# A change to a kernel

A Trainium2 kernel in raw Bass. Each change is traced through the code before it is run; then its result is given, and at the end why.

## The inputs

From the reference program:

~~~python
D_MODEL = 1024
BATCH = 1
SEQ = 256
DEPTH = 4
DEC_BATCH = 8
DEC_SEQ = 1
PAST_LEN = 1024
PAGE_SIZE = 128
N_MIXERS = 3
N_A = (DEPTH + 2) // 3
N_B = (DEPTH + 1) // 3
N_C = DEPTH // 3
EPS = 1e-6
F32 = jnp.float32
M_DINNER = 2 * D_MODEL
M_HEADDIM = 64
M_HEADS = M_DINNER // M_HEADDIM
M_GROUPS = 4
M_DSTATE = 128
M_CONV = 4
M_GN = M_GROUPS * M_DSTATE
M_CONV_DIM = M_DINNER + 2 * M_GN
M_PROJ = M_DINNER + M_CONV_DIM + M_HEADS
M_CHUNK = 128
N_HEADS = 16
HEAD_DIM = D_MODEL // N_HEADS
KV_HEADS = 4
HPG = N_HEADS // KV_HEADS
KV_DIM = KV_HEADS * HEAD_DIM
CMP_BLOCK = 32
CMP_STRIDE = 16
SEL_BLOCK = 64
SEL_TOPK = 16
WINDOW = 512
SEL_QBLK = 32
WIN_QBLK = 128
NSA_PROJ = N_HEADS * HEAD_DIM + 6 * KV_DIM + 3 * N_HEADS
SCALE = HEAD_DIM ** -0.5
REL_BUCKETS = 32
REL_MAX_DIST = 128
H_DK = 128
H_HEADS = D_MODEL // H_DK
H_DV = D_MODEL // H_HEADS
H_CHUNK = 32
MOE_GROUPS = 4
MOE_EPG = 4
MOE_EXPERTS = MOE_GROUPS * MOE_EPG
MOE_TOPK = 2
MOE_FF = 512
~~~

The reference program's inputs, by name, type and shape:

~~~text
x_prompt: float32 [1, 256, 1024]
x_sample: float32 [8, 1, 1024]
state_ssm: float32 [2, 8, 32, 64, 128]
state_conv: float32 [2, 8, 3, 3072]
cache_kv_cmp: float32 [1, 80, 128, 2, 4, 64]
cache_kv_sel: float32 [1, 80, 128, 2, 4, 64]
cache_kv_win: float32 [1, 8, 512, 2, 4, 64]
state_hgrn: float32 [1, 8, 8, 128, 128]
page_table: int32 [8, 8]
norm_g: float32 [4, 2, 1024]
rel_table: float32 [32, 16]
m_w_in: float32 [2, 1024, 5152]
m_conv_w: float32 [2, 4, 3072]
m_conv_b: float32 [2, 3072]
m_dt_bias: float32 [2, 32]
m_a_log: float32 [2, 32]
m_d: float32 [2, 32]
m_norm_g: float32 [2, 2048]
m_w_out: float32 [2, 2048, 1024]
n_w_in: float32 [1, 1024, 2608]
n_q_g: float32 [1, 64]
n_k_g: float32 [1, 3, 64]
n_cmp_pe: float32 [1, 2, 32, 64]
n_cmp_w1: float32 [1, 2, 2048, 64]
n_cmp_w2: float32 [1, 2, 64, 64]
n_w_out: float32 [1, 1024, 1024]
h_w_in: float32 [1, 1024, 4096]
h_lb: float32 [4, 1024]
h_norm_g: float32 [1, 128]
h_w_out: float32 [1, 1024, 1024]
moe_w_rg: float32 [4, 1024, 4]
moe_b_rg: float32 [4, 4]
moe_w_re: float32 [4, 1024, 16]
moe_b_re: float32 [4, 16]
moe_w1: float32 [4, 16, 1024, 512]
moe_w3: float32 [4, 16, 1024, 512]
moe_w2: float32 [4, 16, 512, 1024]
~~~

## The kernel

This version passes the check below. Parts that the changes do not touch are left out, as marked.

~~~python
from contextlib import ExitStack, contextmanager
import numpy as np
import concourse.bass as bass
from concourse import mybir
ALU = mybir.AluOpType
ACT = mybir.ActivationFunctionType
AX = mybir.AxisListType
F32 = mybir.dt.float32
I32 = mybir.dt.int32
U32 = mybir.dt.uint32
D = 1024
LP = 256
NB = 8
T = LP + NB
KT = D // 128
# ... lines 16 to 30 left out
HH = 8
# ... lines 32 to 48 left out
def constants():
# ... lines 50 to 52 left out
    c["ones"] = np.ones((128, 128))
# ... lines 54 to 74 left out
    c["one_of"] = (np.arange(33)[None, :] == 1) * np.ones((128, 1))
# ... lines 76 to 128 left out
        self.bank = [ctx.enter_context(nc.psum_tensor(f"bank{i}", [128, 512], F32)) for i in range(8)]
# ... lines 130 to 160 left out
        self.core = core
# ... lines 162 to 181 left out
def build(nc, I, O):
    with ExitStack() as ctx:
        core = Core(nc, ctx)
        sb, count, bank = core.sb, core.count, core.bank
# ... lines 186 to 201 left out
        ident, ones = cst("ident"), cst("ones")
# ... lines 203 to 256 left out
        def first_norm():
            with ExitStack() as st:
                sq, rs = sb("f_sq", [128, KT, T], ctx=st), sb("f_rs", [128, T], ctx=st)
                with core.block() as block:
# ... lines 261 to 271 left out
                    def _(pe):
                        for c in range(KT):
                            pe.wait_ge(*act_done.at(c + 1))
                            mm = nc.tensor.matmul(bank[0][:, 0:T], ones, sq[:, c], start=(c == 0), stop=(c == KT - 1))
# ... lines 276 to 286 left out
        def route(layer, t, square):
            a = (layer * KT + t) * 20
            nc.tensor.matmul(bank[5][0:32, 0:T], w_rt[:, a:a + 32], uT[:, t], start=(t == 0), stop=(t == KT - 1), skip_group_check=True)
            return nc.tensor.matmul(bank[5][32:33, 0:T], ones[:, 0:1], square, start=(t == 0), stop=(t == KT - 1), skip_group_check=True)
# ... lines 291 to 294 left out
        env = dict(nc=nc, core=core, I=I, O=O, W=W, cst=cst, par=par, xT=xT, uT=uT, eps=eps, w_dt=w_dt, w_gl=w_gl,
                   w_rt=w_rt, scratch=scratch, linker=linker,
                   ident=ident, ones=ones, gain_x=gain_x, route=route,
# ... lines 298 to 316 left out
def ssd_layer(env, count, j, layer):
    (nc, core, I, O, W, cst, par, xT, uT, eps, scratch, linker, ident, ones, w_dt) = (
        env[k] for k in ("nc", "core", "I", "O", "W", "cst", "par", "xT", "uT", "eps", "scratch", "linker", "ident", "ones", "w_dt"))
    bank = core.bank
# ... lines 321 to 362 left out
    with ExitStack() as st:
# ... lines 364 to 398 left out
        with core.block() as block:
# ... lines 400 to 502 left out
            def _(pe):
# ... lines 504 to 598 left out
                def sums(g):
                    pe.wait_ge(*square_done.at(g + 1))
                    for k in range(4):
                        mm = nc.tensor.matmul(bank[7][32 * k:32 * k + 32, 0:T], ones[:, 0:32], zT[:, 4 * g + k], start=(g == 0), stop=(g == NG - 1))
                    if g == NG - 1:
                        mm.then_inc(*sums_made.one())
                def spread_sums():
                    pe.wait_ge(*sums_kept.at(1))
                    nc.tensor.matmul(bank[7][:, 0:T], ones, part[0], start=True, stop=True).then_inc(*sums_spread.one())
# ... lines 608 to 784 left out
            def _(dve):
# ... lines 786 to 886 left out
                for c in range(2):
                    link(nc.vector.tensor_tensor_scan(acT[:, 128 * c:128 * c + 128], ones[0:32], daT[:, 128 * c:128 * c + 128],
# ... lines 889 to 942 left out
def moe(env, layer):
    (nc, core, I, O, W, cst, par, xT, uT, eps, scratch, linker, ident, ones) = (
        env[k] for k in ("nc", "core", "I", "O", "W", "cst", "par", "xT", "uT", "eps", "scratch", "linker", "ident", "ones"))
    count, bank = core.count, core.bank
# ... lines 947 to 951 left out
    with ExitStack() as st:
# ... lines 953 to 1050 left out
        def sum_x(pe, norm, b):
            for c in range(KT):
                pe.wait_ge(*norm["x_squared"].at(c + 1))
                mm = nc.tensor.matmul(bank[b][:, 0:T], ones, x_sq[:, c], start=(c == 0), stop=(c == KT - 1))
# ... lines 1055 to 1069 left out
        with core.block() as block:
# ... lines 1071 to 1223 left out
            def _(pe):
# ... lines 1225 to 1229 left out
                def keep_on(chunks):
                    for k in chunks:
                        nc.tensor.matmul(bank[1][:, 0:T], ones, uT[:, k], start=True, stop=True)
                pe.wait_ge(*mark["group exponents"])
                keep_on(range(0, 3))
                pe.wait_ge(*mark["taken"])
                at = taken[:].rearrange("p t e -> p (t e)")
                nc.tensor.matmul(bank[0][:, 0:(TT + 1) * NE], cst("earlier"), at, start=True, stop=False)
                for d in range(1, TT + 1):
                    mm = nc.tensor.matmul(bank[0][:, d * NE:(TT + 1) * NE], ones, at[:, 0:(TT + 1 - d) * NE], start=False, stop=(d == TT))
                mm.then_inc(*pe_done.one())
                keep_on(range(3, 5))
# ... lines 1242 to 1441 left out
def nsa_layer(env, count):
    (nc, core, I, O, W, cst, par, xT, uT, eps, scratch, linker, ident, ones) = (
        env[k] for k in ("nc", "core", "I", "O", "W", "cst", "par", "xT", "uT", "eps", "scratch", "linker", "ident", "ones"))
    shared, bank = core.count, core.bank
# ... lines 1446 to 1474 left out
    with ExitStack() as layer:
        def sb(name, shape, dt=F32, ctx=layer):
            return core.sb("n_" + name, shape, dt, ctx)
        qT = sb("qT", [128, 8, T])
# ... lines 1479 to 1495 left out
        def normed_tile(j):
            return qT[:, j] if j < 8 else kvT[:, NORMED[j] - 8]
        with ExitStack() as st:
# ... lines 1499 to 1570 left out
            with core.block() as block:
# ... lines 1572 to 1616 left out
                def _(dve):
# ... lines 1618 to 1652 left out
                    def block_queries():
# ... lines 1654 to 1656 left out
                        for p in range(2):
                            for h in range(4):
                                for g2 in range(2):
                                    o = 8 * p + 2 * h + g2
                                    for odd in range(2):
                                        a = 32 * odd + 16 * odd + o
                                        V.tensor_copy(flat[64 * g2:64 * g2 + 64, p, a:a + 64 * 3 + 1:64],
                                                      qT[64 * g2:64 * g2 + 64, 4 * p + h, LP + odd:T:2]).then_inc(*q_blocked.one())
# ... lines 1665 to 1751 left out
                    for t in (1, 0):
                        back = slice(127, None, -1) if t == 0 else slice(255, 127, -1)
                        V.tensor_copy(qR[:, t], qT[:, :, back]).then_inc(*q_turned.one())
# ... lines 1755 to 1800 left out
                def _(pe):
# ... lines 1802 to 1820 left out
                    def tables():
                        pe.wait_ge(*tables_in.at(5))
                        pe.wait_ge(*pe_folded.at(4))
                        for kv in range(2):
                            mm = nc.tensor.matmul(bank[4][0:64, kv:kv + 1], dg[:, kv, 0:64], ones[:, 0:1], start=True, stop=True)
# ... lines 1826 to 1907 left out
                            for b in ORDER:
                                c = 32 * (b // 2)
                                mm = nc.tensor.matmul(bank[5][c:c + 32, 0:64], qblk[:, p, b], kcs[:, p, 64 * b:64 * b + 64],
                                                      start=(b % 2 == 0 and p == 0), stop=(b % 2 == 1 and p == 1), skip_group_check=True)
                        mm.then_inc(*scores_made.one())
                    def turn_gates():
                        pe.wait_ge(*turns_made.at(3))
                        for t in range(2):
                            mm = nc.tensor.transpose(bank[7][:, 128 + 48 * t:176 + 48 * t], gR[:, t], ident[0:48, 0:48])
                        mm.then_inc(*gate_turned.one())
                    def compress_prompt(kv, r0, r1):
                        if kv == 0 and r0 == 0:
                            pe.wait_ge(*w1_in.at(1))
                        for r in range(r0, r1):
                            for g2 in range(2):
                                rows = slice(64 * g2, 64 * g2 + 64)
                                mm = nc.tensor.matmul(bank[4 + 3 * g2][0:64, 32 * kv:32 * kv + 30], w1d[rows, kv, r],
                                                      kvT[rows, 2 * kv:2 * kv + 2, r:r + 16 * 14 + 1:16], start=(r == 0), stop=(r == 31))
                        if r1 == 32:
                            mm.then_inc(*hid_filled.one())
                    def keys_of_prompt():
                        pe.wait_ge(*hid_kept.at(5))
                        nc.tensor.matmul(bank[4][0:64, 0:64], cw2[:, 0], hidp[:, 0].rearrange("p g c -> p (g c)"), start=True, stop=True) \
                            .then_inc(*kk_filled.one())
                    def values_of_prompt():
                        for g in range(4):
                            mm = nc.tensor.matmul(bank[1][0:16, 64 * g:64 * g + 64], hidp[:, 1, g], cw2[:, 1], start=True, stop=True)
                        mm.then_inc(*kk_filled.one())
                    def sum_keys():
                        pe.wait_ge(*kk_done.at(1))
                        nc.tensor.matmul(bank[2][0:64, 0:64], ones64[0:64, 0:64], kk[:, 1], start=True, stop=True).then_inc(*kk_sums.one())
                    def prompt_cmp_scores():
                        pe.wait_ge(*kcp_done.at(4))
                        pe.wait_ge(*q_turned.at(2))
                        for t in range(2):
                            for hd in range(16):
                                p, h, g2 = hd // 8, hd % 8 // 2, hd % 2
                                rows = slice(64 * g2, 64 * g2 + 64)
                                o = 128 * t + 16 * (hd // 2)
                                mm = nc.tensor.matmul(bank[3 * g2][:, o:o + 16], qR[rows, t, 4 * p + h], kcp[rows, p], start=True, stop=True)
                        mm.then_inc(*c_filled.one())
                    def turn_prompt_cmp():
                        pe.wait_ge(*mark["cmp weights"])
                        for t in range(2):
                            for g in range(4):
                                mm = nc.tensor.matmul(bank[1 + t][:, 128 * g:128 * g + 128], p32[:, t, g].rearrange("p h c -> p (h c)"), turn[:],
                                                      start=True, stop=True)
                            mm.then_inc(*c_turned.one())
                    def weights():
                        turn_gates()
                        compress_prompt(0, 0, 32)
                        pe.wait_ge(*mark["pc"])
                        nc.tensor.transpose(bank[5][:, 0:128], pc[:].rearrange("p a b -> p (a b)"), ident)
                        nc.tensor.transpose(bank[5][:, 128:256], pcg[:].rearrange("p a b -> p (a b)"), ident).then_inc(*soft_pe.one())
                        pe.wait_ge(*mark["pcT"])
                        nc.tensor.matmul(bank[6][:, 0:NSEL], pcT[0:64, 0], cst("overlap")[0:64], start=True, stop=True).then_inc(*soft_pe.one())
                        pe.wait_ge(*mark["imp of heads"])
                        nc.tensor.matmul(bank[6][:, 32:32 + NSEL], cst("same_group"), imp[:, 0], start=True, stop=True).then_inc(*soft_pe.one())
                        compress_prompt(1, 0, 32)
                        pe.wait_ge(*mark["win weights"])
                        for k in range(4):
                            mm = nc.tensor.transpose(bank[2][:, 128 * k:128 * k + 128], sw[:, 128 * k:128 * k + 128], ident)
                        mm.then_inc(*soft_pe.one())
                        pe.wait_ge(*mark["sel weights"])
                        for k in range(2):
                            mm = nc.tensor.matmul(bank[3][0:8, 128 * k:128 * k + 128], cst("of_seq"), dg[:, k], start=True, stop=True)
                        mm.then_inc(*soft_pe.one())
                        for k in range(8):
                            mm = nc.tensor.transpose(bank[k // 4][:, 128 * (k % 4):128 * (k % 4) + 128], ss[:, 128 * k:128 * k + 128], ident)
                        mm.then_inc(*soft_pe.one())
                    def values(n):
                        four = range(n, n + 4)
                        for u in four:
                            pe.wait_ge(part_in[u % 8].sem, part_in[u % 8].start + 16 * landed[u])
                        win = of_window(n)
                        keys, k0 = (4, 8) if win else (8, 0)
                        for k in range(keys):
                            for u in four:
                                b, i = seq_of(u), u % NB
                                mm = nc.tensor.matmul(bank[4 + i // 4][32 * (i % 4):32 * (i % 4) + 16, 0:256], pT[:, k0 + k, 16 * b:16 * b + 16],
# ... lines 1988 to 1993 stand in the diff
                        for p in range(2):
                            mm = nc.tensor.matmul(bank[6 + p][:, 16 * b:16 * b + 16], orow[:, i, 128 * p:128 * p + 128], ident[0:16, 0:16],
                                                  start=False, stop=(i == NB - 1), skip_group_check=True)
                        if i == NB - 1:
                            mm.then_inc(*out_turned.one())
                    done = 0
                    for t in range(TILES + 1):
                        tile(t)
                        if done < len(NORMED) and NORMED[done] + 2 <= t:
                            sum_head(done)
                            done += 1
                    assert done == len(NORMED)
                    pe.wait_ge(*tile_taken.at(TILES + 1))
                    compress(0)
                    tables()
                    pe.wait_ge(*tables_kept.at(2))
                    pe.wait_ge(*strip_kept.at(1))
                    pe.wait_ge(*root_inv.at(2))
                    pe.wait_ge(*tables_kept.at(5))
                    for b in range(1, NB):
                        compress(b)
                        for j in range(3 * b - 3, min(3 * b, len(NORMED))):
                            spread_root(j)
                    pe.wait_ge(*normed.at(len(NORMED)))
                    pe.wait_ge(*hidden.at(2 * NB - 2))
                    scores(0)
                    second_layer()
                    kc_sum()
                    scores(4)
                    kc_spread_root()
                    for n in range(NB, 2 * NB, 4):
                        scores(n)
                    cmp_scores()
                    weights()
                    keys_of_prompt()
                    pe.wait_ge(*mark["new weights"])
                    kw = dict(stop=False, skip_group_check=True)
                    for p in range(2):
                        for br in range(2):
                            nc.tensor.matmul(bank[6 + p][:, 0:128], vnew[:, br, p], pn[:, br], start=(br == 0), **kw)
                        for q in range(4):
                            nc.tensor.matmul(bank[6 + p][:, 32 * q:32 * q + 32], vcs[:, q, 128 * p:128 * p + 128], pcT[:, 1, 32 * q:32 * q + 32],
                                             start=False, **kw)
                    sum_keys()
                    pe.wait_ge(*mark["turned"])
# ... lines 2039 to 2047 stand in the diff
                    for i in range(4, NB):
                        turn_rows(i)
                @block.scalar
                def _(act):
                    def take(t):
                        act.wait_ge(*tile_filled.at(t + 1))
                        m = t - 1
                        if t and m % 2 and m // 2 < used_slots - 2:
                            act.sem_inc(*W.free[(first + m // 2) % SLOTS].one())
                        if t == 0:
                            nc.scalar.activation(glT[:], bank[0][0:48, 0:T], ACT.Sigmoid).then_inc(*tile_taken.one())
                            return
                        dst = qT[:, m] if m < 8 else kvT[:, m - 8]
                        if m in NORMED:
                            j = NORMED.index(m)
                            if j >= 2:
                                act.wait_ge(*sums_made.at(j - 1))
                            nc.scalar.activation(sq[:, j % 2], bank[t % 4][:, 0:T], ACT.Square).then_inc(*squared.one())
                        nc.scalar.copy(dst, bank[t % 4][:, 0:T]).then_inc(*tile_taken.one())
                    def half(k):
                        b, kv = k // 2, k % 2
                        act.wait_ge(*cmp_filled.at(k + 1))
                        if k >= 2:
                            act.wait_ge(*hidden.at(k - 1))
                        nc.scalar.copy(half0[:, kv], bank[2 * (b % 2) + kv][0:64, 0:256].rearrange("p (g c) -> p g c", g=4)).then_inc(*half_kept.one())
                        act.wait_ge(*hidden.at(k + 1))
                        h = hid[:, kv, :, b, 0:NCMP]
                        nc.scalar.activation(h, h, ACT.Silu, bias=pebias[:, kv:kv + 1]).then_inc(*hid_done.one())
                    for t in range(TILES + 1):
                        take(t)
                    act.wait_ge(*sums_made.at(len(NORMED)))
                    act.wait_ge(*root_inv.at(1))
                    nc.scalar.activation(rsT[0:16], bank[5][0:16, 0:T], ACT.Sqrt, bias=eps[0:16, 1:2], scale=1.0).then_inc(*rooted.one())
                    nc.scalar.activation(rsT[32:40], bank[5][32:40, 0:T], ACT.Sqrt, bias=eps[32:40, 0:1], scale=1 / 64).then_inc(*rooted.one())
                    act.wait_ge(*tables_kept.at(1))
                    for k in range(2 * NB):
                        half(k)
                    for g in range(4):
                        act.wait_ge(*kc_made.at(g + 1))
                        nc.scalar.copy(kc[:, g], bank[(2, 4, 6, 7)[g]][0:64, :])
                        nc.scalar.activation(kc_sq[:, g], bank[(2, 4, 6, 7)[g]][0:64, :], ACT.Square).then_inc(*kc_squared.one())
                    act.wait_ge(*kc_sums.at(1))
                    nc.scalar.activation(kcr[:], bank[6][0:4, :], ACT.Sqrt, bias=eps[0:4, 0:1], scale=1 / 64).then_inc(*kc_root.one())
                    act.wait_ge(*mark["cmp max"])
                    nc.scalar.activation(pc[:, 0, 0:NCMP], pc[:, 0, 0:NCMP], ACT.Exp, bias=st_[:, 0:1], accum_out=st_[:, 3:4]).then_inc(*soft_act.one())
                    act.wait_ge(*mark["win max"])
                    nc.scalar.activation(sw, sw, ACT.Exp, bias=st_[:, 2:3], accum_out=st_[:, 7:8]).then_inc(*soft_act.one())
                    act.wait_ge(*mark["sel max"])
                    nc.scalar.activation(ss, ss, ACT.Exp, bias=st_[:, 1:2], accum_out=st_[:, 9:10]).then_inc(*soft_act.one())
                    act.wait_ge(*zeroed.at(1))
                    act.wait_ge(*hid_filled.at(2))
                    for kv in range(2):
                        for g2 in range(2):
                            nc.scalar.activation(hidp[:, kv, g2:4:2, 0:NCMPP],
                                                 bank[4 + 3 * g2][0:64, 32 * kv:32 * kv + 30].rearrange("p (a c) -> p a c", a=2),
                                                 ACT.Silu, bias=pebias[:, kv:kv + 1]).then_inc(*hid_kept.one())
                    act.wait_ge(*gate_turned.at(1))
                    nc.scalar.copy(gate[:].rearrange("p t c -> p (t c)"), bank[7][:, 128:224]).then_inc(*hid_kept.one())
                    act.wait_ge(*kk_filled.at(1))
                    nc.scalar.copy(kk[:, 0], bank[4][0:64, 0:64])
                    nc.scalar.activation(kk[:, 1], bank[4][0:64, 0:64], ACT.Square).then_inc(*kk_done.one())
                    act.wait_ge(*kk_sums.at(1))
                    nc.scalar.activation(kk[:, 2], bank[2][0:64, 0:64], ACT.Sqrt, bias=eps[0:64, 0:1], scale=1 / 64).then_inc(*kk_root.one())
                    act.wait_ge(*mark["shifted"])
                    nc.scalar.activation(sc, sc, ACT.Exp).then_inc(*c_exped.one())
                    for t in range(2):
                        act.wait_ge(*c_turned.at(t + 1))
                        nc.scalar.copy(p32T[:, t].rearrange("p g q -> p (g q)"), bank[1 + t][:]).then_inc(*c_kept.one())
            W.used += used_slots
        UNITS = [(t, p, br) for t, p in ((1, 0), (1, 1), (0, 0), (0, 1)) for br in range(2)]
        n = len(UNITS)
        m = 2 * n
        uses = ["vT0", "vT1"] + [f"P{u}{x}" for u in range(m) for x in range(UNITS[u // 2][0] + 1)]
        use_no = {name: q for q, name in enumerate(uses)}
        RING = 3
        s_filled, added, exped, factored = count("s_filled"), count("added"), count("exped"), count("factored")
        filled, read, valued, out_kept = count("filled"), count("read"), count("valued"), count("out_kept")
        def spare_bank(name):
            return bank[4 + use_no[name] % RING]
        def last_turn(u):
# ... lines 2128 to 2335 left out
def hgrn_layer(env, count, layer):
    (nc, core, I, O, W, cst, par, xT, uT, eps, scratch, linker, ident, ones) = (
        env[k] for k in ("nc", "core", "I", "O", "W", "cst", "par", "xT", "uT", "eps", "scratch", "linker", "ident", "ones"))
    bank = core.bank
# ... lines 2340 to 2365 left out
    with ExitStack() as st:
        def sb(name, shape, dt=F32):
            return core.sb("h_" + name, shape, dt, st)
        qT, fT, vT, gT = (sb(n, [128, HH, T]) for n in ("qT", "fT", "vT", "gT"))
# ... lines 2370 to 2382 left out
        oT, sq = qT, vT
# ... lines 2384 to 2390 left out
        with core.block() as block:
# ... lines 2392 to 2438 left out
            def _(pe):
# ... lines 2440 to 2466 left out
                def attend(j):
# ... lines 2468 to 2472 left out
                    for h in (2 * j, 2 * j + 1):
                        for t in range(2):
                            tl = slice(128 * t, 128 * t + 128)
                            o = 256 * (h % 2) + 128 * t
                            mm = nc.tensor.matmul(bank[7][:, o:o + 128], ke[:, h, tl], qT[:, h, tl], start=True, stop=True)
# ... lines 2478 to 2494 left out
                def rows(j):
# ... lines 2496 to 2501 left out
                    for h in (2 * j, 2 * j + 1):
                        o = LP * (h % 2)
                        for t in range(2):
                            nc.tensor.matmul(b[:, o + 128 * t:o + 128 * t + 128], vn[:, t, 128 * h:128 * h + 128], att[:, h, t],
                                             start=True, stop=False, skip_group_check=True)
                            for c in range(max(4 * t, 1), 4 * t + 4):
                                mm = nc.tensor.matmul(b[:, o + HC * c:o + HC * c + HC], states[:, c - 1, h], qT[:, h, HC * c:HC * c + HC],
                                                      start=False, stop=True, skip_group_check=True)
                    mm.then_inc(*o_made.one())
                def read_states(half):
# ... lines 2512 to 2514 left out
                    for h in range(HH):
                        for r in range(4):
                            b = 4 * half + r
                            mm = nc.tensor.matmul(bank[5 + h // 4][32 * r:32 * r + 32, 128 * (h % 4):128 * (h % 4) + 128],
                                                  qT[:, h, LP + b:LP + b + 1].to_broadcast([128, 32]), state_of(b)[:, h], start=True, stop=True)
# ... lines 2520 to 2609 left out
            def _(act):
                def take(p):
# ... lines 2612 to 2614 left out
                    dst, f = ((fT, ACT.Sigmoid), (vT, ACT.Copy), (qT, ACT.Silu), (gT, ACT.Silu))[p // 8]
# ... lines 2616 to 2709 left out
            def _(dve):
                link = linker(dve, gate_dve)
                def decay_q(h):
# ... lines 2713 to 2715 left out
                    V.tensor_tensor(qT[:, h, 0:LP], qT[:, h, 0:LP], ex[:, h], ALU.mult).then_inc(*q_decayed.one())
# ... lines 2717 to 2900 left out
    I = {k: nc.dram_tensor("in_" + k, a.shape, mybir.dt.from_np(a.dtype), kind="ExternalInput").ap() for k, a in arrays.items()}
# ... lines 2902 to 2905 left out
~~~

## The check

Each version is built for the chip and then run in the instruction-level simulator with its race detector on. The run must end, and the outputs must be finite and agree with the reference within bounds. A version can fail by a data race, a semaphore race, a deadlock, NaN or inf, wrong values, a read of memory that it has not written, or a refusal by the build. The simulator fills memory that was never written with NaN and refuses most reads of bytes that still belong to an earlier tile. The race detector takes semaphore waits and drains, with what follows from them, as order. Queue order serves between TensorE's matmuls and transposes, except in the row-tile case below; on another engine it does not order a compute instruction's write after an earlier compute instruction's read, whatever the distance. It also counts as data races, when nothing orders them, two engines on one PSUM bank and 32-partition quadrant, reads included; two matmuls from different row tiles of one tiling mode into one bank and quadrant; and two Pool instructions in which different Q7 cores both read or both write the same 16 partitions, the cores being counted from each operand's start partition. A wait on an engine's compute instruction covers its earlier compute instructions. Most reads of SBUF or PSUM bytes last written under another tensor's name are refused, padding included.

## Change 1, to the kernel above

~~~diff
--- before.py
+++ after.py
@@ -1988,6 +1988,9 @@
                                                       part(u)[:, k], start=(not win and k == 0), stop=(win and k == keys - 1), skip_group_check=True)
                                 if k == keys - 1:
                                     mm.then_inc(*part_used.one())
+                    def keep_on(b, n):
+                        for k in range(n):
+                            nc.tensor.matmul(bank[b][:, 0:T], ones, qT[:, k % KT], start=True, stop=True)
                     def turn_rows(i):
                         pe.wait_ge(*rows_kept.at(i + 1))
                         b = ORDER[i]
@@ -2039,9 +2042,11 @@
                     values_of_prompt()
                     values(2 * NB)
                     prompt_cmp_scores()
+                    keep_on(2, 12)
                     values(2 * NB + 4)
                     values(3 * NB)
                     turn_prompt_cmp()
+                    keep_on(0, 5)
                     values(3 * NB + 4)
                     for i in range(4):
                         turn_rows(i)
~~~

### Trace

1. The diff, in order.
   - Hunk 1 defines `keep_on(b, n)` inside PE's function. It issues n matmuls into `bank[b][:, 0:T]`, T = 264, with `ones` stationary and `qT[:, k % KT]` moving, start and stop both True. It has no wait and no increment.
   - Hunk 2a calls `keep_on(2, 12)` between `prompt_cmp_scores()` and `values(2 * NB + 4)`.
   - Hunk 2b calls `keep_on(0, 5)` between `turn_prompt_cmp()` and `values(3 * NB + 4)`.

2. Operands. `ones` comes from `env` and is 128×128. `qT = sb("qT", [128, 8, T])` has eight tiles. For n = 12 the indices are 0, 1, …, 7, 0, 1, 2, 3; for n = 5 they are 0..4. Each output has 128 partitions and 264 fp32 columns, 1056 bytes, inside one 2 KiB bank. All are fp32, with SBUF inputs and PSUM output. No memory is allocated.

3. Are all bytes of `qT` written before the read? ACT's `take(t)` copies `bank[t % 4][:, 0:T]` to `qT[:, m]` for m = 0..7, which covers all 264 columns. PE waits `tile_taken.at(TILES + 1)` and later `normed.at(len(NORMED))`. The raw copies and the normalization are therefore ordered before the new reads.

4. Could another engine write `qT` during the new reads? The printed DVE uses after normalization, `q_blocked` and `q_turned`, only read it. Decoder results leave banks 6 and 7 after `out_turned`, raised at i = 7, later on PE than both calls, so a write taken from them would be ordered. The DVE lines of this stage are left out; no printed line shows a conflicting write.

5. Bank 2 at the first call. Its previous PE writes are the four window transposes of `sw`, and `sum_keys` into `[0:64, 0:64]`. Are their readers finished?
   - ACT reads the key sums: it waits `kk_sums.at(1)` and takes Sqrt of `bank[2][0:64, 0:64]` into `kk[:, 2]`, incrementing `kk_root`.
   - `prompt_cmp_scores` waits `kcp_done.at(4)`. Those are the keys normalized with that root; the DVE lines joining `kk_root` to `kcp_done` are left out, but the data dependency runs sums, root, keys.
   - The window transposes must be evacuated for `pT`, and PE passed `mark["turned"]` before `values(2 * NB)`. The already present `sum_keys` overwrites part of that bank even earlier.
   On the printed chain, both readers come before trip 0 of the call.

6. Does anything read bank 2 while trips 0..11 run? Compressed scores use `bank[3 * g2]`, banks 0 and 3. `values` uses banks 4 and 5. Turned rows use 6 and 7. DVE reading the scores in banks 0 and 3 meets no write from this call. ACT next reads bank 2 at `c_turned.at(2)`, raised after `turn_prompt_cmp`'s t = 1 matmuls. Those are queued after the filler, and the Trainium skill's TensorE page says MATMULs complete in program order. They rewrite all 512 columns with start=True, so no filler value survives.

7. Bank 0 at the second call. The last content is the g2 = 0 compressed scores, columns 0..255. Could DVE still be reading them? The chain is `c_filled`, DVE reads and shifts the scores, `mark["shifted"]`, ACT exponentiates SBUF `sc`, then `mark["cmp weights"]`. `turn_prompt_cmp` waits on that last mark before the call. The weights depend on values taken from bank 0, so the reads are behind PE. The earlier `ss` transposes are behind `mark["turned"]`.

8. While `keep_on(0, 5)` runs, ACT copies banks 1 and 2 into `p32T`, different banks. Row readers use 4 and 5.

9. Accumulation bits. The Trainium skill's PSUM page says a first matmul clears bits over its own bank and written quadrants. The open group in banks 6 and 7 continues through `turn_rows` with start=False, and the `values` groups live in 4 and 5. Clearing banks 0 and 2 touches neither; trips within a call each start afresh.

10. Row tiles. `prompt_cmp_scores` contracts 64 rows at partition 0 or 64 and the filler contracts 128, a different tiling mode. The K = 64 writers of bank 2 (`sum_keys`) and bank 0 (scores) have in any case finished through the chains of steps 5 and 7. Neighbouring transposes and `turn_prompt_cmp` span the full rows.

11. Counts and progress. No semaphore changes. `mm` inside the other helpers is local to them, so each `then_inc` keeps its instruction. PE is delayed by 17 finite matmuls and gains no wait, so no cycle forms.

12. Weighing: no printed access collides. The riskiest new access is trip 0 into bank 2 against ACT's Sqrt read, ordered by `pe.wait_ge(*kcp_done.at(4))`. Residual doubt lies in the omitted DVE stage. The forecast is that the version meets the check.

Verdict before the run: it passes the check (chance of passing: 88 in 100).

### Result

The version passed the check. It also gave the right result on a Trainium2 chip.

## Why change 1 passed

A near version failed with a data race:

~~~text
PsumBankConflict: PSUM bank conflict (core 0): DVE READ(bank3) and the earlier PE WRITE(bank3) both use PSUM bank 3, partitions 0-31, and nothing orders them: the earlier instruction is PE instruction #2057 and engine DVE is only synchronized with PE instructions through #2048.
Prior Instruction I-7826 :  PE Matmult out=[dt.float32@bank3_set:[[512, 128], [1, 264]]] in=[dt.float32@n_qT_set:[[2112, 128], [1, 264]], dt.float32@consts_set+128:[[1438, 128], [1, 128]]] start_tensor_calc=True stop_tensor_calc=True tile_size=(128, 128) tile_position=(0, 0) 
[cut]
~~~

From that version to this one:

~~~diff
--- before.py
+++ after.py
@@ -1989,7 +1989,7 @@
                                 if k == keys - 1:
                                     mm.then_inc(*part_used.one())
-                    def keep_on(n):
+                    def keep_on(b, n):
                         for k in range(n):
-                            nc.tensor.matmul(bank[3][:, 0:T], ones, qT[:, k % KT], start=True, stop=True)
+                            nc.tensor.matmul(bank[b][:, 0:T], ones, qT[:, k % KT], start=True, stop=True)
                     def turn_rows(i):
                         pe.wait_ge(*rows_kept.at(i + 1))
@@ -2043,9 +2043,9 @@
                     values(2 * NB)
                     prompt_cmp_scores()
-                    keep_on(12)
+                    keep_on(2, 12)
                     values(2 * NB + 4)
                     values(3 * NB)
                     turn_prompt_cmp()
-                    keep_on(5)
+                    keep_on(0, 5)
                     values(3 * NB + 4)
                     for i in range(4):
~~~

The filler writes PSUM without a wait, so each call needs a bank whose readers have already finished. The riskiest place is right after `prompt_cmp_scores()`, whose scores lie in `bank[3 * g2]`, banks 0 and 3, released by `c_filled`. `keep_on(2, 12)` avoids both. Bank 2 last held the `sw` transposes and the `sum_keys` result. PE passed `mark["turned"]` and, inside `prompt_cmp_scores`, `pe.wait_ge(*kcp_done.at(4))`. The links from these to the readers are in left-out DVE lines, so they are likely the protection. `keep_on(0, 5)` comes after the first line of `turn_prompt_cmp`, `pe.wait_ge(*mark["cmp weights"])`, and those weights derive from the scores that DVE takes from bank 0.

The near version wrote `bank[3][:, 0:T]` at the first call. Its message has DVE reading bank 3, ordered only through PE #2048, against filler #2057. That filler reads `qT` tile 0, so it is k = 0 or 8 of one call. If #2048 is the last score matmul, #2057 is k = 8 of the twelve, which is likely but not stated. The rule is one PSUM bank and quadrant, two engines, nothing ordering them. It comes from the check and message, and the Trainium skill's page "PSUM — Partial Sum Buffer" describes the same collision, reads included.

The trace in hindsight. The forecast was right. Steps 5, 6 and 7 decided it: bank 2 is already drained at the first call, no score read meets it, and bank 0 is refilled only behind `mark["cmp weights"]`. Step 5 rests on left-out lines for the link from `kk_root` to `kcp_done` and for the evacuation of the window transposes. Step 7 rests on them for the DVE reads before `mark["shifted"]`, and step 4 for DVE writes to `qT`. The result settles these for the checker: no race was reported. The separate chip run gave the right result. The trace saw that DVE reads banks 0 and 3 during the first call, which is exactly the conflict the near version met.

To carry over. When filler matmuls without waits are added to PE, check for each call which engine may still read the target PSUM bank, and find the PE wait before the call that covers that reader; a bank just filled by the preceding matmuls is not free.
